# Broadcast of the mLSTM stabiliser rows moved into the MLA phase, with one buffer row per head in the y_b area

A Trainium2 kernel in raw Bass, reviewed for correctness before it was run.

## The reference

~~~python
import jax, jax.numpy as jnp
from jax import lax
import numpy as np
D_MODEL = 2048
BATCH = 1
SEQ = 256
DEPTH = 1
CHUNK = 64
Q_BLOCK = 128
N_MEM = 256
EPS = 1e-6
MLA_HEADS = 16
Q_LORA_RANK = 512
KV_LORA_RANK = 512
QK_NOPE_DIM = 128
QK_ROPE_DIM = 64
V_HEAD_DIM = 128
ROPE_BASE = 10000.0
MLA_WIDTH = MLA_HEADS * V_HEAD_DIM
MLSTM_HEADS = 8
MLSTM_QK_DIM = 128
MLSTM_V_DIM = 256
MLSTM_CONV = 4
MLSTM_QK_WIDTH = MLSTM_HEADS * MLSTM_QK_DIM
MLSTM_V_WIDTH = MLSTM_HEADS * MLSTM_V_DIM
CROSS_HEADS = 4
CROSS_HEAD_DIM = 128
CROSS_WIDTH = CROSS_HEADS * CROSS_HEAD_DIM
D_FF = 5632
FFN_CONV = 3
IN_SPLITS = (Q_LORA_RANK, KV_LORA_RANK, QK_ROPE_DIM,
             MLSTM_QK_WIDTH, MLSTM_QK_WIDTH, MLSTM_V_WIDTH, MLSTM_HEADS, MLSTM_HEADS, MLSTM_V_WIDTH,
             D_MODEL, D_MODEL)
IN_WIDTH = (Q_LORA_RANK + KV_LORA_RANK + QK_ROPE_DIM + 2 * MLSTM_QK_WIDTH + MLSTM_V_WIDTH
            + 2 * MLSTM_HEADS + MLSTM_V_WIDTH + 2 * D_MODEL)
kernel_name = "hybrid_mla_mlstm_gated_streaming_layer"
def rms_norm(x, g):
    xf = x.astype(jnp.float32)
    y = xf * lax.rsqrt(jnp.mean(xf * xf, axis=-1, keepdims=True) + EPS)
    return (y * g.astype(jnp.float32)).astype(x.dtype)
def causal_dwconv(x, w):
    k_width, s = w.shape[0], x.shape[1]
    xp = jnp.pad(x, ((0, 0), (k_width - 1, 0), (0, 0)))
    return sum(xp[:, j:j + s] * w[j] for j in range(k_width))
def rope_tables(positions):
    inv_freq = ROPE_BASE ** (-jnp.arange(0, QK_ROPE_DIM, 2, dtype=jnp.float32) / QK_ROPE_DIM)
    ang = positions.astype(jnp.float32)[..., None] * inv_freq
    return jnp.cos(ang), jnp.sin(ang)
def apply_rope(x, cos, sin):
    half = x.shape[-1] // 2
    x1, x2 = x[..., :half], x[..., half:]
    return jnp.concatenate([x1 * cos - x2 * sin, x2 * cos + x1 * sin], axis=-1).astype(x.dtype)
def mla_attention(z_qa, z_kv, z_kpe, cos, sin, g_qa, w_qb, g_kva, w_kvb,
                  g_qn_nope, g_qn_pe, g_kn_nope, g_kn_pe):
    b, s, _ = z_qa.shape
    q = (rms_norm(z_qa, g_qa) @ w_qb).reshape(b, s, MLA_HEADS, QK_NOPE_DIM + QK_ROPE_DIM)
    kv = (rms_norm(z_kv, g_kva) @ w_kvb).reshape(b, s, MLA_HEADS, QK_NOPE_DIM + V_HEAD_DIM)
    q_nope = rms_norm(q[..., :QK_NOPE_DIM], g_qn_nope)
    q_pe = apply_rope(rms_norm(q[..., QK_NOPE_DIM:], g_qn_pe), cos[:, :, None], sin[:, :, None])
    k_nope = rms_norm(kv[..., :QK_NOPE_DIM], g_kn_nope)
    v = kv[..., QK_NOPE_DIM:]
    k_pe = apply_rope(rms_norm(z_kpe, g_kn_pe), cos, sin)
    scale = (QK_NOPE_DIM + QK_ROPE_DIM) ** -0.5
    outs = []
    for j in range(s // Q_BLOCK):
        q0, q1 = j * Q_BLOCK, (j + 1) * Q_BLOCK
        k_end = q1
        sc = (jnp.einsum('bqhd,bkhd->bhqk', q_nope[:, q0:q1], k_nope[:, :k_end])
              + jnp.einsum('bqhr,bkr->bhqk', q_pe[:, q0:q1], k_pe[:, :k_end])).astype(jnp.float32) * scale
        q_chunk = (q0 + jnp.arange(Q_BLOCK)) // CHUNK
        k_chunk = jnp.arange(k_end) // CHUNK
        sc = jnp.where(k_chunk[None, :] <= q_chunk[:, None], sc, -jnp.inf)
        p = jax.nn.softmax(sc, axis=-1).astype(v.dtype)
        outs.append(jnp.einsum('bhqk,bkhd->bqhd', p, v[:, :k_end]))
    return jnp.concatenate(outs, axis=1).reshape(b, s, MLA_WIDTH)
def mlstm(zq, zk, zv, zi, zf, zo, conv_qk, b_if, g_hnorm):
    b, s, _ = zq.shape
    h_, dk, dv, l_ = MLSTM_HEADS, MLSTM_QK_DIM, MLSTM_V_DIM, CHUNK
    nc = s // l_
    qk = jax.nn.silu(causal_dwconv(jnp.concatenate([zq, zk], axis=-1), conv_qk))
    def to_chunks(t, d):
        return t.astype(jnp.float32).reshape(b, nc, l_, h_, d).transpose(1, 0, 3, 2, 4)
    q = to_chunks(qk[..., :MLSTM_QK_WIDTH], dk) * (dk ** -0.5)
    k = to_chunks(qk[..., MLSTM_QK_WIDTH:], dk)
    v = to_chunks(zv, dv)
    gates = (jnp.concatenate([zi, zf], axis=-1) + b_if).astype(jnp.float32)
    def gate_chunks(t):
        return t.reshape(b, nc, l_, h_).transpose(1, 0, 3, 2)
    log_i = gate_chunks(gates[..., :h_])
    bcum = jnp.cumsum(gate_chunks(jax.nn.log_sigmoid(gates[..., h_:])), axis=-1)
    causal = jnp.tril(jnp.ones((l_, l_), dtype=bool))
    def step(carry, inp):
        c_mat, n_vec, m = carry
        qc, kc, vc, bc, ic = inp
        logw = jnp.where(causal, bc[..., :, None] - bc[..., None, :] + ic[..., None, :], -jnp.inf)
        inter = bc + m[..., None]
        m_t = jnp.maximum(inter, jnp.max(logw, axis=-1))
        w_intra = jnp.exp(logw - m_t[..., None])
        w_inter = jnp.exp(inter - m_t)
        sc = jnp.einsum('bhtd,bhsd->bhts', qc, kc) * w_intra
        num = w_inter[..., None] * jnp.einsum('bhtd,bhde->bhte', qc, c_mat) + jnp.einsum('bhts,bhse->bhte', sc, vc)
        den = w_inter * jnp.einsum('bhtd,bhd->bht', qc, n_vec) + jnp.sum(sc, axis=-1)
        h = num / jnp.maximum(jnp.abs(den), jnp.exp(-m_t))[..., None]
        b_last = bc[..., -1]
        logu = b_last[..., None] - bc + ic
        m_new = jnp.maximum(b_last + m, jnp.max(logu, axis=-1))
        decay = jnp.exp(b_last + m - m_new)
        u = jnp.exp(logu - m_new[..., None])
        c_mat = decay[..., None, None] * c_mat + jnp.einsum('bhs,bhsd,bhse->bhde', u, kc, vc)
        n_vec = decay[..., None] * n_vec + jnp.einsum('bhs,bhsd->bhd', u, kc)
        return (c_mat, n_vec, m_new), h
    init = (jnp.zeros((b, h_, dk, dv), jnp.float32), jnp.zeros((b, h_, dk), jnp.float32),
            jnp.zeros((b, h_), jnp.float32))
    _, h = lax.scan(step, init, (q, k, v, bcum, log_i))
    h = h.transpose(1, 0, 3, 2, 4).reshape(b, s, h_, dv)
    h = rms_norm(h, g_hnorm).reshape(b, s, MLSTM_V_WIDTH).astype(zq.dtype)
    return h * jax.nn.sigmoid(zo)
def cross_attend(u, mm, wq_c, wk_c, wv_c, g_cq, g_ck, wo_c):
    b, s, _ = u.shape
    n_mem = mm.shape[1]
    q = rms_norm((u @ wq_c).reshape(b, s, CROSS_HEADS, CROSS_HEAD_DIM), g_cq)
    k = rms_norm((mm @ wk_c).reshape(b, n_mem, CROSS_HEADS, CROSS_HEAD_DIM), g_ck)
    v = (mm @ wv_c).reshape(b, n_mem, CROSS_HEADS, CROSS_HEAD_DIM)
    sc = jnp.einsum('bqhd,bkhd->bhqk', q, k).astype(jnp.float32) * (CROSS_HEAD_DIM ** -0.5)
    p = jax.nn.softmax(sc, axis=-1).astype(v.dtype)
    o = jnp.einsum('bhqk,bkhd->bqhd', p, v).reshape(b, s, CROSS_WIDTH)
    return o @ wo_c
def conv_glu_ffn(u, w_up, conv_ffn, b_conv_ffn, w_down):
    h = causal_dwconv(u @ w_up, conv_ffn) + b_conv_ffn
    return (jax.nn.silu(h[..., :D_FF]) * h[..., D_FF:]) @ w_down
def hybrid_layer(x, mem, cos, sin, g_mix, w_in, g_qa, w_qb, g_kva, w_kvb, g_qn_nope, g_qn_pe,
                 g_kn_nope, g_kn_pe, conv_qk, b_if, g_hnorm, p_a, p_b, w_out, g_cross, g_mem,
                 wq_c, wk_c, wv_c, g_cq, g_ck, wo_c, g_ffn, w_up, conv_ffn, b_conv_ffn, w_down):
    split_points = [int(p) for p in np.cumsum(IN_SPLITS)[:-1]]
    z = rms_norm(x, g_mix) @ w_in
    z_qa, z_kv, z_kpe, zq, zk, zv, zi, zf, zo, gate_a, gate_b = jnp.split(z, split_points, axis=-1)
    y_a = mla_attention(z_qa, z_kv, z_kpe, cos, sin, g_qa, w_qb, g_kva, w_kvb,
                        g_qn_nope, g_qn_pe, g_kn_nope, g_kn_pe)
    y_b = mlstm(zq, zk, zv, zi, zf, zo, conv_qk, b_if, g_hnorm)
    merged = jax.nn.sigmoid(gate_a) * (y_a @ p_a) + jax.nn.sigmoid(gate_b) * (y_b @ p_b)
    x = x + merged @ w_out
    x = x + cross_attend(rms_norm(x, g_cross), rms_norm(mem, g_mem), wq_c, wk_c, wv_c, g_cq, g_ck, wo_c)
    x = x + conv_glu_ffn(rms_norm(x, g_ffn), w_up, conv_ffn, b_conv_ffn, w_down)
    return x
def setup_inputs(seed: int = 0) -> dict:
    key = jax.random.key(seed)
    ks = iter(jax.random.split(key, 64))
    f32 = jnp.float32
    def w(shape, fan_in):
        return jax.random.normal(next(ks), (DEPTH,) + shape, f32) * (fan_in ** -0.5)
    def gain(shape):
        return 1.0 + 0.05 * jax.random.normal(next(ks), (DEPTH,) + shape, f32)
    x = jax.random.normal(next(ks), (BATCH, SEQ, D_MODEL), f32)
    mem = jax.random.normal(next(ks), (BATCH, N_MEM, D_MODEL), f32)
    offset = jax.random.randint(next(ks), (BATCH, 1), 0, 4096, dtype=jnp.int32)
    positions = (offset + jnp.arange(SEQ, dtype=jnp.int32)[None, :]).astype(jnp.int32)
    b_i = 0.1 * jax.random.normal(next(ks), (DEPTH, MLSTM_HEADS), f32)
    b_f = jnp.linspace(3.0, 6.0, MLSTM_HEADS, dtype=f32)[None, :] + 0.1 * jax.random.normal(next(ks), (DEPTH, MLSTM_HEADS), f32)
    return {
        "x": x,
        "mem": mem,
        "positions": positions,
        "g_mix": gain((D_MODEL,)),
        "w_in": w((D_MODEL, IN_WIDTH), D_MODEL),
        "g_qa": gain((Q_LORA_RANK,)),
        "w_qb": w((Q_LORA_RANK, MLA_HEADS * (QK_NOPE_DIM + QK_ROPE_DIM)), Q_LORA_RANK),
        "g_kva": gain((KV_LORA_RANK,)),
        "w_kvb": w((KV_LORA_RANK, MLA_HEADS * (QK_NOPE_DIM + V_HEAD_DIM)), KV_LORA_RANK),
        "g_qn_nope": gain((QK_NOPE_DIM,)),
        "g_qn_pe": gain((QK_ROPE_DIM,)),
        "g_kn_nope": gain((QK_NOPE_DIM,)),
        "g_kn_pe": gain((QK_ROPE_DIM,)),
        "conv_qk": w((MLSTM_CONV, 2 * MLSTM_QK_WIDTH), MLSTM_CONV),
        "b_if": jnp.concatenate([b_i, b_f], axis=-1),
        "g_hnorm": gain((MLSTM_HEADS, MLSTM_V_DIM)),
        "p_a": w((MLA_WIDTH, D_MODEL), MLA_WIDTH),
        "p_b": w((MLSTM_V_WIDTH, D_MODEL), MLSTM_V_WIDTH),
        "w_out": w((D_MODEL, D_MODEL), D_MODEL),
        "g_cross": gain((D_MODEL,)),
        "g_mem": gain((D_MODEL,)),
        "wq_c": w((D_MODEL, CROSS_WIDTH), D_MODEL),
        "wk_c": w((D_MODEL, CROSS_WIDTH), D_MODEL),
        "wv_c": w((D_MODEL, CROSS_WIDTH), D_MODEL),
        "g_cq": gain((CROSS_HEAD_DIM,)),
        "g_ck": gain((CROSS_HEAD_DIM,)),
        "wo_c": w((CROSS_WIDTH, D_MODEL), CROSS_WIDTH),
        "g_ffn": gain((D_MODEL,)),
        "w_up": w((D_MODEL, 2 * D_FF), D_MODEL),
        "conv_ffn": w((FFN_CONV, 2 * D_FF), FFN_CONV),
        "b_conv_ffn": 0.01 * jax.random.normal(next(ks), (DEPTH, 2 * D_FF), f32),
        "w_down": w((D_FF, D_MODEL), D_FF),
    }
def reference(x, mem, positions, g_mix, w_in, g_qa, w_qb, g_kva, w_kvb, g_qn_nope, g_qn_pe,
              g_kn_nope, g_kn_pe, conv_qk, b_if, g_hnorm, p_a, p_b, w_out, g_cross, g_mem,
              wq_c, wk_c, wv_c, g_cq, g_ck, wo_c, g_ffn, w_up, conv_ffn, b_conv_ffn, w_down):
    cos, sin = rope_tables(positions)
    for l in range(DEPTH):
        x = hybrid_layer(x, mem, cos, sin, g_mix[l], w_in[l], g_qa[l], w_qb[l], g_kva[l], w_kvb[l],
                         g_qn_nope[l], g_qn_pe[l], g_kn_nope[l], g_kn_pe[l], conv_qk[l], b_if[l],
                         g_hnorm[l], p_a[l], p_b[l], w_out[l], g_cross[l], g_mem[l], wq_c[l], wk_c[l],
                         wv_c[l], g_cq[l], g_ck[l], wo_c[l], g_ffn[l], w_up[l], conv_ffn[l],
                         b_conv_ffn[l], w_down[l])
    return x
_drawn_inputs = setup_inputs
def setup_inputs(seed=0):
    import zlib
    import numpy as np
    out = dict(_drawn_inputs(seed))
    spreads = {}
    factors = {'g_qa': 8.0,
     'g_kva': 8.0,
     'g_qn_nope': 8.0,
     'g_qn_pe': 8.0,
     'g_kn_nope': 8.0,
     'g_kn_pe': 8.0,
     'g_hnorm': 3.684,
     'g_cross': 8.0,
     'g_mem': 7.056,
     'g_cq': 8.0,
     'g_ck': 8.0,
     'b_conv_ffn': 54.561,
     'g_ffn': 8.0}
    for name, (base, spread) in spreads.items():
        noise = np.random.default_rng([zlib.crc32(name.encode()), seed]).standard_normal(out[name].shape)
        drawn = base * np.exp(spread * noise) if base else spread * noise
        out[name] = __import__('jax').numpy.asarray(drawn.astype(out[name].dtype))
    for name, factor in factors.items():
        out[name] = (out[name] * factor).astype(out[name].dtype)
    return out
~~~

## The kernel before

This version passed the check below.

Parts that the change does not touch are left out, as marked.

~~~python
import math
import numpy as np
from contextlib import ExitStack
import concourse.bass as bass
from concourse import mybir
F32 = mybir.dt.float32
F32R = mybir.dt.float32r
BF16 = mybir.dt.bfloat16
I32 = mybir.dt.int32
ALU = mybir.AluOpType
ACT = mybir.ActivationFunctionType
AX_X = mybir.AxisListType.X
P = 128
D = 2048
T = 256
TT = T // P
KC = D // P
HALF_ROOT = math.sqrt(0.5)
EPS = 1e-6
LORA = 512
LC = LORA // P
MLA_HEADS = 16
PAIRS = MLA_HEADS // 2
NOPE, ROPE = 128, 64
ROPE_BASE = 10000.0
MLA_SCALE = float(NOPE + ROPE) ** -0.5
ML_HEADS, ML_DK, ML_DV = 8, 128, 256
ML_SCALE = float(ML_DK) ** -0.5
CROSS_HEADS = 4
CROSS_SCALE = 128.0 ** -0.5
D_FF = 5632
FC = D_FF // P
CHUNK = 64
BLK = 512
NBLK = D // BLK
KPB = KC // 2
SLOTS = 4
N_NARROW = 2
G_QA = 0
G_NARROW = G_QA + KPB
G_KV = G_NARROW + N_NARROW
G_QK = G_KV + KPB
G_MLA = G_QK + KPB
MLA_PER = 2 + 2 + KPB
G_ML = G_MLA + PAIRS * MLA_PER
G_MERGE = G_ML + NBLK * KPB
G_WOUT = G_MERGE + 4 * NBLK * KPB - KPB
G_CK = G_WOUT + (NBLK - 1) * KPB
G_WOUTS = [G_WOUT, G_WOUT + KPB, G_WOUT + 2 * KPB, G_CK + KPB]
G_CQ = G_WOUTS[3] + KPB
G_CV = G_CQ + KPB
G_WO = G_CV + KPB
G_UP = G_WO + NBLK * 2
UP_ITER = D_FF // BLK
UP_PER = 2 * KPB
G_DOWN = G_UP + UP_ITER * UP_PER
QN = FC // 2
FAST_AT = ((4, 7, 10, 13, 15, 17, 19), (4, 7, 9, 12, 14, 17, 19))
FORMS = max(len(at) for at in FAST_AT)
# ... lines 60 to 63 left out
ORDER = [_order(at) for at in FAST_AT]
FAST = [(j, p, ORDER[j][p] // 2 - 1) for j in range(2) for p in FAST_AT[j]]
G_END = G_DOWN + FC * 2
N5, N7, N6, N3 = (slice(i * P, (i + 1) * P) for i in range(4))
COLS = {}
# ... lines 69 to 75 left out
NCOLS = _at
# ... lines 77 to 87 left out
def build(nc, x, x_t, mem, mem_by_feature, positions, cols_d, mats_d, stream, out):
    ctx = ExitStack()
    with ctx:
        def sb(name, shape, dt=F32):
            return ctx.enter_context(nc.sbuf_tensor(name, shape, dt))
        made = {}
        def sem(name):
            if name not in made:
                made[name] = ctx.enter_context(nc.semaphore(name))
            return made[name]
        def region(name, nbytes, *plans):
            res = {}
            for plan in plans:
                with ExitStack() as s:
                    for tname, shape, dt in plan:
                        res[tname] = s.enter_context(nc.sbuf_tensor(tname, shape, dt))
            ctx.enter_context(nc.sbuf_tensor(name, [P, nbytes // 4], F32))
            return res
        cols = sb("cols", [P, NCOLS])
        mats = sb("mats", [P, 5 * P])
        ident, rot = mats[:, 0:P], mats[:, P:2 * P]
        mean_nope, mean_pe, tri = mats[:, 2 * P:3 * P], mats[:, 3 * P:4 * P], mats[:, 4 * P:5 * P]
        tiny = sb("tiny", [P, 64])
        a_tok = sb("a_tok", [P, TT, 8])
        e_tok = sb("e_tok", [P, TT, 8])
        w_raw = sb("w_raw", [P, SLOTS, 1024])
        w_hi = sb("w_hi", [P, SLOTS, 1024], F32R)
        w_lo = sb("w_lo", [P, SLOTS, 1024], F32R)
        ur = region("u_ru", KC * 2 * T * 4, [("u", [P, KC, 2, T], F32R)],
                    [("u_hi", [P, 4, BLK], F32R), ("h_hi_b", [P, 12, 2, T], F32R)])
        u, u_hi, h_hi_b = (ur[n] for n in ("u", "u_hi", "h_hi_b"))
        rb = region("rb_rc", 2 * 32768,
                    [("y_a", [P, KC, 2, T], F32R), ("y_b", [P, KC, 2, T], F32R)],
                    [("rb_pad", [P, 8192], F32), ("qa_t", [P, LC, 2, T], F32R), ("kv_t", [P, LC, 2, T], F32R)],
                    [("mem_t", [P, KC, 2, T], F32R), ("mem_tok", [P, TT, D], F32), ("mem_raw", [P, KC, T], F32)],
                    [("rb_pad2", [P, 8192], F32), ("ck", [P, 4, T], F32), ("cv", [P, TT, BLK], F32),
                     ("cq", [P, 4, T], F32), ("c_sq", [P, 2, BLK], F32),
                     ("c_p", [P, 4, TT, T], F32), ("c_pt", [P, 4, TT, T], F32)],
                    [("h_ff", [P, FC, T], F32), ("n_hi_pad", [P, 7, BLK], F32), ("n_sum_b", [P, 3, BLK], F32)],
                    [("h_lo", [P, FC, T], F32R), ("n_hi", [P, 7, BLK], F32R), ("n_lo_b", [P, 3, BLK], F32R)])
        y_a, y_b, qa_t, kv_t, mem_t = rb["y_a"], rb["y_b"], rb["qa_t"], rb["kv_t"], rb["mem_t"]
        mem_tok, mem_raw, ck, cv, cq, c_sq, c_p, c_pt, h_ff, h_lo, n_hi, n_sum_b, n_lo_b = (
            rb[n] for n in ("mem_tok", "mem_raw", "ck", "cv", "cq", "c_sq", "c_p", "c_pt", "h_ff", "h_lo", "n_hi",
                            "n_sum_b", "n_lo_b"))
        DV1 = ML_DV + 2
        zv_b = TT * ML_HEADS * DV1 * 4
        zz = region(
            "zz", 16448 + 16384 + 24 * 1024,
            [("x0_t", [P, KC + KC * T], F32), ("x0_tok", [P, TT, D], F32)],
            [("zv_pad", [P, zv_b // 4], F32), ("lat_tok", [P, 2, TT, LORA], F32), ("kpx", [ROPE, 3, T], F32),
             ("zi8", [8, T], F32), ("zf8", [8, T], F32), ("g8a", [8, T], F32), ("g8b", [8, T], F32)],
            [("v_aug", [P, TT, ML_HEADS, DV1], F32), ("qk", [P, 16, T], F32),
             ("kpe", [P, 2, T], F32), ("ncm", [8, T], F32), ("cos_g", [P, TT, ROPE], F32),
             ("sin_g", [P, TT, ROPE], F32),
             ("gq", [P, 2, T], F32), ("gk", [P, 2, T], F32), ("gp", [P, T], F32),
             ("q_tok", [P, TT, 2, P], F32), ("k_tok", [P, TT, 2, P], F32),
             ("pe_n", [P, TT, 2, ROPE], F32), ("pe_tok", [P, TT, 2, ROPE], F32), ("pe_b", [P, TT, 2, ROPE], F32),
             ("v_pair", [P, TT, 2, P], F32), ("pr", [P, 2, 384], F32), ("prt", [P, 2, 384], F32),
             ("r0_bc", [P, 1, T], F32)],
            [("mpad", [P, zv_b // 4 + 16 * T], F32), ("k_st", [P, 2, T], F32), ("npad", [P, T], F32),
             ("sig", [P, TT, BLK], F32), ("v_st", [P, TT, 2, DV1], F32R), ("m_st", [P, 2, T], F32),
             ("w_ml", [P, 2, 384], F32), ("w_ml_hi", [P, 2, 384], F32R), ("hn", [P, 2, TT, T], F32),
             ("junk", [P, T], F32)],
            [("v_low", [P, TT, ML_HEADS, DV1], F32R), ("low_pad", [P, 16 * T + 3 * T + TT * BLK + 4 * DV1 + 2 * T], F32),
             ("w_low", [P, 2, 384], F32R)],
            [("mg_t", [P, KC, 2, T], F32R), ("mg_pad", [P, (zv_b + 16384 + 3072 - 32768) // 4], F32),
             ("mg_sig", [P, TT, BLK], F32), ("sgb", [P, TT, BLK], F32), ("mg_a", [P, TT, BLK], F32),
             ("mg", [P, TT, BLK], F32)],
            [("x_pad", [P, 4096], F32), ("yc", [P, 4, 2, T], F32R), ("x_pad2", [P, 2048], F32),
             ("x_tok", [P, TT, D], F32), ("x_sq", [P, TT, BLK], F32)],
            [("ua", [P, 4, T], F32), ("ub", [P, 4, T], F32), ("xa", [P, 4, T], F32), ("xb", [P, 4, T], F32)],
            [("dpad", [P, 4096], F32), ("u_sum", [P, 4, BLK], F32), ("r_diag", [P, TT, P], F32),
             ("r_bc", [P, 1, T], F32), ("dpad2", [P, 1024 + 512 + 4096], F32), ("n_sum_a", [P, 4, BLK], F32)],
            [("h_hi_c", [P, 8, 2, T], F32R), ("u_lo", [P, 4, BLK], F32R), ("dpad3", [P, 512], F32),
             ("h_hi_a", [P, 3, 2, T], F32R), ("dpad4", [P, 4096], F32), ("n_lo_a", [P, 4, BLK], F32R)])
        (x0_t, x0_tok, lat_tok, kpx, zi8, zf8, g8a, g8b, v_aug, qk, kpe, ncm, cos_g, sin_g, gq, gk, gp, q_tok,
         k_tok, pe_n, pe_tok, pe_b, v_pair, pr, prt, r0_bc, sig, k_st, m_st, w_ml, w_ml_hi, v_st, junk, v_low, w_low, hn, mg_t, sgb, mg_a, mg, x_sq, yc, x_tok, ua, ub, xa, xb, u_sum, r_diag, r_bc, n_sum_a, h_hi_c, u_lo, h_hi_a, n_lo_a) = (
            zz[n] for n in ("x0_t", "x0_tok", "lat_tok", "kpx", "zi8", "zf8", "g8a", "g8b", "v_aug", "qk", "kpe",
                            "ncm", "cos_g", "sin_g", "gq", "gk", "gp", "q_tok", "k_tok", "pe_n", "pe_tok", "pe_b",
                            "v_pair", "pr", "prt", "r0_bc",
                            "sig", "k_st", "m_st", "w_ml", "w_ml_hi", "v_st", "junk", "v_low", "w_low", "hn", "mg_t", "sgb", "mg_a", "mg", "x_sq", "yc",
                            "x_tok", "ua", "ub", "xa", "xb", "u_sum", "r_diag", "r_bc", "n_sum_a",
                            "h_hi_c", "u_lo", "h_hi_a", "n_lo_a"))
        cos_t, sin_t = (q_tok[:, t, :, :].rearrange("p h d -> p (h d)") for t in range(TT))
        m_rms, y_rms, r_rms = tiny[:, 0:12], tiny[:, 12:24], tiny[:, 40:52]
        r0_diag = k_tok
        z_qk = v_aug[:].rearrange("p t h d -> p (t h d)")[:, 12 * DV1:12 * DV1 + 4 * T].rearrange("p (m t) -> p m t", m=4)
        z_low = v_aug[:].rearrange("p t h d -> p (t h d)")[:, 8 * DV1:8 * DV1 + 4 * T].rearrange("p (m t) -> p m t", m=4)
        r_x0, eps_x0 = tiny[:, 62:64], tiny[:, 24:26]
        def x0_part(kc):
            return x0_t[:, KC + kc * T:KC + (kc + 1) * T], x0_t[:, kc:kc + 1]
        def by_token(a):
            return a.rearrange("p (t g) -> p t g", t=TT)
        def heads(a):
            return a.rearrange("p t (h d) -> p t h d", h=2)
        ps = ctx.enter_context(nc.psum_tensor("ps", [P, 8, BLK], F32))
        GEMM, ATT = 0, 4
        LAT_T = (GEMM + 2, ATT + 2)
        STORES = [(bank, (bank % 4) // 2, (2 * (bank // 4) + bank % 2) * BLK) for bank in range(4, 8)]
        def h_high(q):
            p = ORDER[0].index(q)
            home, first = (h_hi_a, 0) if p < 3 else (h_hi_b, 3) if p < 15 else (h_hi_c, 15)
            return home[:, p - first, :, :]
        def h_pair(tensor, q):
            return tensor[:, 2 * q:2 * q + 2, :]
        def n_low(i):
            return n_lo_a[:, i, :] if i < 4 else n_lo_b[:, i - 4, :]
        def pair_slots(w, s):
# ... lines 196 to 210 left out
        MEM_AT = {1: {3: 0, 5: 1, 7: 2}, 2: {1: 3, 2: 4, 3: 5, 5: 6, 6: 7}}
        block = ctx.enter_context(nc.Block())
        @block.sync
        def _(sp):
# ... lines 215 to 238 left out
            turns = G_END // SLOTS - 3
            with sp.Fori(0, turns) as j:
                for g in range(SLOTS):
                    sp.wait_ge(lo_made, SLOTS * j + (2 * SLOTS + g + 1))
                    sp.wait_ge(landed[g], 16)
                    sp.dma_start(w_raw[:, g, :],
                                 stream[bass.ds(SLOTS * j + (3 * SLOTS + g), 1)].rearrange("o p n -> p (o n)")
                                 ).then_inc(landed[g], 16)
            for g in range(G_END - G_END % SLOTS, G_END):
                sp.wait_ge(lo_made, g - SLOTS + 1)
                sp.dma_start(w_raw[:, g % SLOTS, :], stream[g]).then_inc(landed[g % SLOTS], 16)
            sp.wait_ge(sem("half_made"), 1)
            for t in range(TT):
                sp.dma_start(out[t * P:(t + 1) * P, 0:1024], x_tok[:, t, 0:1024]).then_inc(sem("stored"), 16)
            for i, (bank, t, at) in enumerate(STORES):
                sp.wait_ge(sem("out_made"), i + 1)
                sp.dma_start(out[t * P:(t + 1) * P, at:at + BLK], x_tok[:, t, at:at + BLK]
                             ).then_inc(sem("stored"), 16)
            sp.wait_ge(sem("stored"), 16 * (TT + len(STORES)))
        @block.gpsimd
        def _(pool):
            pool.wait_ge(landed[3], 48)
            pool.dma_start(mats[:], mats_d).then_inc(sem("consts_landed"), 16)
            pool.dma_start(cols[:], cols_d).then_inc(sem("consts_landed"), 16)
            pool.dma_start(gq[:, 0, :].bitcast(I32), positions.partition_broadcast(P)).then_inc(sem("consts_landed"), 16)
            pool.wait_ge(sem("kpe_made"), 3)
            pool.dma_start(kpe[ROPE:2 * ROPE, 1, :], kpe[0:ROPE, 0, :]).then_inc(sem("kpe_copied"), 16)
            pool.wait_ge(sem("mla_T"), 3 * PAIRS)
            for j in range(NBLK):
                if j:
                    pool.wait_ge(sem("ml_arg"), 4 * j)
                for i in range(2):
                    row = ncm[2 * j + i:2 * j + i + 1, :]
                    pool.dma_start(m_st[:, i, :], row.unsqueeze(1).broadcast_to([1, P, T])).then_inc(sem("m_landed"), 16)
            pool.wait_ge(w_used, G_WOUT)
            for i in range(2):
                pool.dma_start(mem_raw[:, KPB * i:KPB * (i + 1), :].rearrange("p k t -> p (k t)"),
                               mem_by_feature[:, KPB * i * T:KPB * (i + 1) * T]).then_inc(sem(f"memf_landed{i}"), 16)
            pool.wait_ge(sem("mg_lo"), 2 * NBLK)
            for t in range(TT):
                pool.dma_start(x_tok[:, t, :], x[t * P:(t + 1) * P, :]).then_inc(sem(f"x_again{t}"), 16)
            for t in range(TT):
                pool.dma_start(mem_tok[:, t, :], mem[t * P:(t + 1) * P, :]).then_inc(sem(f"mem_landed{t}"), 16)
        @block.tensor
        def _(pe):
            def by_tokens(pos, c, act, kc0, last_kc, banks, half_ready=False):
                s = pos.slot(c)
                for k in range(2):
                    kc = kc0 + k
                    if half_ready:
                        pe.wait_ge(sem("norm_lo"), kc + 1)
                    if k or not half_ready:
                        pe.wait_ge(lo_made, pos.n(c) + 1)
                    else:
                        pe.wait_ge(sem("x0_steps"), c + 2)
                    for t in range(TT):
                        a_hi, a_lo = (act[:, kc, half, t * P:(t + 1) * P] for half in (0, 1))
                        b_hi, b_lo = (w[:, s, k * BLK:(k + 1) * BLK] for w in (w_hi, w_lo))
                        o = ps[:, banks + t, :]
                        pe.matmul(o, a_hi, b_hi, start=(kc == 0), stop=False)
                        pe.matmul(o, a_hi, b_lo, start=False, stop=False)
# ... lines 300 to 351 left out
            for c in range(KPB):
                by_tokens(pos, G_KV + c, u, 2 * c, KC - 1, ATT + 2)
                if c == 1:
                    pe.wait_ge(sem("consts_landed"), 48)
                    pe.wait_ge(sem("r_diag"), TT)
                    spread(r0_diag[:, :, 0, :], ATT + 1)
                if c == 4:
# ... lines 359 to 387 left out
            def mla_pass(pos, it, filler):
# ... lines 389 to 416 left out
                for h in range(2):
                    for t in range(TT):
                        mm = pe.transpose(ps[:, A0, h * T + t * P:h * T + (t + 1) * P], q_tok[:, t, h, :], ident)
                mm.then_inc(sem("mla_T"), 1)
                fill(1)
                fill(2)
                pe.wait_ge(sem("mla_tok"), 4 * it + 3)
                for t in range(TT):
                    mm = pe.transpose(ps[:, A1, t * P:(t + 1) * P], pe_tok[:, t, :, :].rearrange("p h d -> p (h d)"),
                                      ident)
                mm.then_inc(sem("mla_T"), 1)
                pe.wait_ge(sem("mla_tok"), 4 * it + 4)
                pe.wait_ge(sem("v_made"), it + 1)
                for h in range(2):
                    for t in range(TT):
                        mm = pe.transpose(ps[:, A2, h * T + t * P:h * T + (t + 1) * P], k_tok[:, t, h, :], ident)
                mm.then_inc(sem("mla_T"), 1)
                fill(3)
                scores, probs_t = (A3, A1), (A0, A2)
# ... lines 436 to 558 left out
            def tok_T(pre, src, bank):
                pe.wait_ge(sem("c_tok"), ("ck", "cq").index(pre) + 1)
                for b in range(2):
                    for h in (2 * b, 2 * b + 1):
# ... lines 563 to 624 left out
            def up_pass(pos, first):
                for c in range(KPB):
# ... lines 627 to 631 left out
                    if first and c == 5:
                        pe.wait_ge(sem("r_diag"), 2 * TT)
                        spread(r_diag, ATT)
                if first:
                    pe.wait_ge(sem("r_bc"), 2)
                for c in range(KPB):
                    by_features_wide(pos, KPB + c, u, 2 * c, GEMM + 4)
# ... lines 639 to 658 left out
            def down_fast(j, p):
# ... lines 660 to 674 left out
                pe.wait_ge(lo_made, g + 1)
                three(e1, h_high(q)[:, 0, early], h_lo[:, k1, early], *weights(s0, right), begin, end).then_inc(w_used, 1)
                pe.wait_ge(lo_made, g + 2)
                three(c11, h_high(q)[:, 1, early], h_lo[:, k2, early], *weights(s1, left), False, False)
# ... lines 679 to 684 left out
                three(e6, *form(N6), *sums(2), begin, end)
                three(c21, h_high(q)[:, 1, late], h_lo[:, k2, late], *sums(3), False, False).then_inc(sem("fast_done"), 1)
            for j in range(2):
                for p in range(QN):
# ... lines 689 to 709 left out
        def _(act):
# ... lines 711 to 992 left out
            def merge_pass(pos, it, last):
                for c in range(2 * KPB):
                    split(pos, c)
                for t in range(TT):
                    act.activation(sgb[:, t, :], ps[:, GEMM + 2 + t, :], ACT.Sigmoid, scale=r_x0[:, t:t + 1]).then_inc(sem("sgb_made"), 1)
                for c in range(2 * KPB, 3 * KPB):
                    split(pos, c)
# ... lines 1000 to 1033 left out
            def tok_squares(pre, bank):
                act.activation(c_sq[:], ps[:, bank:bank + 2, :], ACT.Square).then_inc(sem("c_sqd"), 1)
            def tok_root(pre, rms):
                act.wait_ge(sem("c_mv"), ("ck", "cq").index(pre) + 1)
                act.activation(rms, rms, ACT.Sqrt).then_inc(sem("c_rt"), 1)
            for c in range(KPB):
# ... lines 1040 to 1087 left out
            act.wait_ge(sem("norm_r"), 2)
            act.activation(cv[:, 0, :], ps[:, GEMM + 2, :], ACT.Copy, scale=r_mem[:, 0:1]).then_inc(sem("cv_v"), 1)
            act.wait_ge(sem("c_pT"), 3)
            act.activation(c_pt[:, 2, :, :], ps[:, ATT + 2, :].rearrange("p (s t) -> p s t", s=TT),
# ... lines 1092 to 1118 left out
            def up_pass(pos, j, first, forms=None):
                for c in range(KPB):
# ... lines 1121 to 1132 left out
                    if first and c == 5:
                        act.wait_ge(sem("r_spread"), 2)
                        act.activation(r_bc[:, 0, :], ps[:, ATT, 0:T], ACT.Copy).then_inc(sem("r_bc"), 1)
                for c in range(KPB):
                    if c == 0:
# ... lines 1138 to 1141 left out
                    if c == 3:
                        act.wait_ge(sem("up_taps"), 16 * j + 8)
                        act.activation(ua[:], ua[:], ACT.Silu).then_inc(sem("up_silu"), 1)
            def forms_high(i):
                act.wait_ge(sem("n_sums"), 4 * i + 4)
                src = n_sum_a[:, bass.ds(i, 1), :] if i_home == 0 else n_sum_b[:, bass.ds(i - 4, 1), :]
                act.activation(n_hi[:, bass.ds(i, 1), :], src, ACT.Copy).then_inc(sem("n_high"), 1)
            def stage(p):
                q = ORDER[0][p]
                act.wait_ge(sem("h_made"), q // 2 + 1 if p < 15 else UP_ITER)
                act.activation(h_high(q), h_pair(h_ff, q), ACT.Copy).then_inc(sem("h_high"), 1)
            up_pass(Pos(G_UP), 0, True)
            up_pass(Pos(G_UP + UP_PER), 1, False)
# ... lines 1155 to 1187 left out
            for n in range(2 * QN):
# ... lines 1189 to 1197 left out
                if n % QN == FAST_AT[n // QN][-1] + 1:
                    act.wait_ge(sem("fast_done"), len(FAST_AT[0]) if n < QN else len(FAST))
                    act.activation(u_sum[:, 0, :], ps[:, 4 * (1 - n // QN), :], ACT.Copy).then_inc(sem("extras_read"), 1)
        @block.vector
        def _(dve):
# ... lines 1203 to 1254 left out
            TWO_PI = 2 * np.pi
# ... lines 1256 to 1258 left out
            BIG = 1.5 * 2.0 ** 23
            PI_IN = 3.1415925
            angle = prt[:, 0, 0:T]
            def angles():
# ... lines 1263 to 1272 left out
                step(TS(gk[:, 1, :], gk[:, 1, :], -PI_IN, PI_IN, ALU.max, ALU.min))
                TS(gk[:, 0, :], gk[:, 0, :], -PI_IN, PI_IN, ALU.max, ALU.min).then_inc(sem("small_made"), 1)
            def x0_stats():
                dve.wait_ge(sem("norm_ss"), TT)
# ... lines 1277 to 1279 left out
            def x0_root():
# ... lines 1281 to 1284 left out
                for t in range(TT):
                    TS(r0_diag[:, t, 0, :], ident, r_x0[:, t:t + 1], float(P), ALU.mult, ALU.mult
                       ).then_inc(sem("r_diag"), 1)
            def latent_mean(i):
                dve.wait_ge(sem("lat_ss"), TT * (i + 1))
# ... lines 1290 to 1308 left out
            dve.wait_ge(w_used, G_NARROW + N_NARROW)
            dve.wait_ge(sem("r_bc"), 1)
            TTo(gp[:], ps[:, ATT, 0:T], r0_bc[:, 0, :], ALU.mult).then_inc(sem("small_made"), 1)
            for c in range(KPB):
                split(pos, G_KV + c)
# ... lines 1314 to 1363 left out
            def scale_qk(i):
# ... lines 1365 to 1367 left out
                step(TTo(z_qk, ps[:, GEMM:GEMM + 4, 0:T], z_low, ALU.add))
                TTo(z_qk, z_qk, r0_bc[:].broadcast_to([P, 4, T]), ALU.mult).then_inc(sem("z_made"), 1)
            def conv_tap(i, tap):
                dve.wait_ge(sem("cv_first"), 4 * i + 4)
# ... lines 1372 to 1374 left out
                for m in range(4):
                    row = 4 * i + m
                    STT(qk[:, row, lag:T], z_qk[:, m, 0:T - lag], col("conv_qk", 16 * i + (4 * m + tap)),
                        qk[:, row, lag:T], ALU.mult, ALU.add).then_inc(sem("cv_taps"), 1)
            dve.wait_ge(w_used, G_QK + KPB)
            scale_qk(0)
            def mla_pass(pos, it, taps=None):
# ... lines 1382 to 1394 left out
                dve.wait_ge(sem("sqq_made"), it + 1)
                dve.tensor_reduce(m[:, :, 0:2], heads(prt[:, :, 0:T]), AX_X, ALU.add).then_inc(rp, 1)
                dve.tensor_reduce(m[:, :, 2:4], heads(prt[:, :, T:384]), AX_X, ALU.add).then_inc(rp, 1)
                dve.wait_ge(rp, n + 2)
                TS(m[:, :, 0:2], m[:, :, 0:2], 1.0 / NOPE, EPS, ALU.mult, ALU.add).then_inc(sem("ms_made"), 1)
# ... lines 1400 to 1402 left out
                inverse_root(0, 4, 3)
                TTo(pe_n[:], heads(ps[:, ATT:ATT + 2, T:384]), rms(2, ROPE), ALU.mult).then_inc(rp, 1)
                TTo(q_tok[:], heads(ps[:, ATT:ATT + 2, 0:T]), rms(0, P), ALU.mult).then_inc(sem("mla_tok"), 1)
                split(pos, 3)
                dve.wait_ge(sem("sqk_made"), it + 1)
                dve.tensor_reduce(m[:, :, 4:6], heads(pr[:, :, 0:T]), AX_X, ALU.add).then_inc(rp, 1)
                dve.wait_ge(rp, n + 7)
                TS(m[:, :, 4:6], m[:, :, 4:6], 1.0 / NOPE, EPS, ALU.mult, ALU.add).then_inc(sem("ms_made"), 1)
# ... lines 1411 to 1423 left out
                inverse_root(4, 6, 11)
                TTo(k_tok[:], heads(ps[:, ATT + 2:ATT + 4, 0:T]), rms(4, P), ALU.mult).then_inc(sem("mla_tok"), 1)
                split(pos, 5)
                split(pos, 6)
                dve.wait_ge(sem("mla_T"), 3 * it + 3)
                TS(gk[:].rearrange("p h t -> p (h t)"), ps[:, ATT + 2, :], g_qk, None, ALU.mult
                   ).then_inc(sem("gk_made"), 1)
# ... lines 1431 to 1454 left out
                    conv_tap(taps, 2)
                split(pos, 9)
                if taps is not None:
                    conv_tap(taps, 1)
                dve.wait_ge(sem("pT"), 2 * it + 2)
                dve.wait_ge(sem("pt_1"), it + 1)
                dve.tensor_copy(prt[:, 0, :], ps[:, ATT, 0:384]).then_inc(sem("pt_ready"), 2)
                split(pos, 10)
                if taps is not None:
                    conv_tap(taps, 0)
                split(pos, 11)
                dve.wait_ge(sem("ya_hi"), it + 1)
                TTo(y_a[:, pair_rows(it), 1, :], ps[:, ATT + 3, :].rearrange("p (h t) -> p h t", h=2),
                    y_a[:, pair_rows(it), 0, :].bitcast(F32), ALU.subtract).then_inc(sem("ya_lo"), 1)
                if taps is not None and taps < 3:
                    scale_qk(taps + 1)
            dve.wait_ge(sem("tables"), 4)
            for j in range(4):
                mla_pass(Pos(G_MLA + j * MLA_PER), j, taps=j)
            dve.wait_ge(sem("cv_taps"), 48)
            dve.memset(v_aug[:, :, :, ML_DV:DV1], 1.0)
            with dve.Fori(0, 3) as j:
                mla_pass(Pos(G_MLA + 4 * MLA_PER, j, MLA_PER), j + 4)
            mla_pass(Pos(G_MLA + 7 * MLA_PER), 7)
            def exponents(j):
                dve.wait_ge(sem("m_landed"), 32 * j + 32)
                for i in range(2):
                    TS(w_ml[:, i, 0:T], m_st[:, i, :], a_tok[:, 0, bass.ds(2 * j + i, 1)], 0.0, ALU.add, ALU.min
                       ).then_inc(sem("ml_arg"), 1)
                    TS(w_ml[:, i, T:T + P], m_st[:, i, P:T], a_tok[:, 1, bass.ds(2 * j + i, 1)], 0.0, ALU.add,
                       ALU.min).then_inc(sem("ml_arg"), 1)
            def triangles(j):
                for i in range(2):
                    dve.wait_ge(sem("ml_w"), 4 * j + (i + 1))
                    for d in (0, T):
                        TTo(w_ml[:, i, d:d + P], w_ml[:, i, d:d + P], tri, ALU.mult).then_inc(sem("ml_formed"), 1)
            def values_low(j):
                dve.wait_ge(sem("kv_staged"), 2 * j + 2)
                two = slice(2 * j, 2 * j + 2)
                TTo(v_low[:, :, two, :], v_aug[:, :, two, :], v_st[:].bitcast(F32), ALU.subtract)
            def head_lows(j):
                for i in range(2):
                    dve.wait_ge(sem("yb_hi"), 4 * j + 2 * (i + 1))
                    for half in range(2):
                        k = 2 * i + half
                        STT(y_b[:, bass.ds(4 * j + k, 1), 1, :].rearrange("p o t -> p (o t)"),
                            ps[:, ATT + 2 + i, half * T:(half + 1) * T], dcol("g_hnorm", 4 * j + k),
                            y_b[:, bass.ds(4 * j + k, 1), 0, :].bitcast(F32).rearrange("p o t -> p (o t)"),
                            ALU.mult, ALU.subtract).then_inc(sem("yb_lo"), 1)
            def mlstm_pass(pos, j):
                dve.wait_ge(sem("ml_scored"), j + 1)
                for i in range(2):
                    dve.wait_ge(sem("ml_formed"), 6 * j + 2 * (i + 1))
                    STT(w_ml[:, i, :], ps[:, ATT + i, 0:384], ML_SCALE, w_ml[:, i, :], ALU.mult, ALU.mult
                        ).then_inc(sem("ml_formed"), 1)
                split(pos, 0)
                if j:
# ... lines 1512 to 1537 left out
                for i in range(2):
                    for t in range(TT):
                        k = 2 * i + t
                        STT(hn[:, i, t, :], hn[:, i, t, :], tiny[:, 52 + k:53 + k],
                            sig[:, t, i * ML_DV:(i + 1) * ML_DV], ALU.mult, ALU.mult).then_inc(sem("yb_tok"), 1)
                split(pos, 5)
                if j < NBLK - 1:
# ... lines 1545 to 1553 left out
            exponents(0)
            dve.wait_ge(sem("attended"), PAIRS)
            triangles(0)
            values_low(0)
            for j in range(NBLK):
                mlstm_pass(Pos(G_ML + j * KPB), j)
            def merge_pass(pos, it, last):
# ... lines 1561 to 1563 left out
                for t in range(TT):
                    TTo(mg_a[:, t, :], ps[:, GEMM + t, :], sig[:, t, :], ALU.mult).then_inc(sem("mg_parts"), 1)
                for c in range(KPB, 3 * KPB):
                    split(pos, c)
                dve.wait_ge(sem("sgb_made"), TT * it + TT)
                for t in range(TT):
                    TTo(mg[:, t, :], ps[:, ATT + t, :], sgb[:, t, :], ALU.mult).then_inc(sem("mg_parts"), 1)
                dve.wait_ge(sem("mg_parts"), 2 * TT * it + 2 * TT)
                TTo(mg[:], mg[:], mg_a[:], ALU.add).then_inc(sem("mg_made"), 1)
                if not last:
                    for c in range(3 * KPB, 3 * KPB + 4):
# ... lines 1575 to 1618 left out
            def tok_norm(pre, rms, bank, dst):
                dve.wait_ge(sem("c_rt"), ("ck", "cq").index(pre) + 1)
                step(dve.reciprocal(rms, rms))
                TTo(dst.rearrange("p (g d) -> p g d", d=P), by_head(ps[:, bank:bank + 2, :]),
                    rms.unsqueeze(2).broadcast_to([P, 8, P]), ALU.mult).then_inc(sem("c_tok"), 1)
            for c in range(KPB):
                split(Pos(G_CK), c)
# ... lines 1626 to 1629 left out
            STT(k_rms.rearrange("p (t h) -> p t h", t=TT), k_rms.rearrange("p (t h) -> p t h", t=TT), 1.0 / P,
                eps_mem.unsqueeze(2).broadcast_to([P, TT, CROSS_HEADS]), ALU.mult, ALU.add).then_inc(sem("c_mv"), 1)
            for c in range(KPB):
                split(Pos(G_WOUTS[3]), c)
# ... lines 1634 to 1646 left out
            STT(q_rms.rearrange("p (t h) -> p t h", t=TT), q_rms.rearrange("p (t h) -> p t h", t=TT), 1.0 / P,
                eps_x1.unsqueeze(2).broadcast_to([P, TT, CROSS_HEADS]), ALU.mult, ALU.add).then_inc(sem("c_mv"), 1)
            split(Pos(G_CV), 0)
            tok_norm("cq", q_rms, ATT + 2, cq_tok)
# ... lines 1651 to 1673 left out
            dve.wait_ge(w_used, G_CV + KPB)
            TS(cv[:, 1, :], ps[:, GEMM + 3, :], r_mem[:, 1:2], None, ALU.mult).then_inc(sem("cv_v"), 1)
            split(Pos(G_CV), 7)
            for b in range(2):
                dve.wait_ge(sem("yc_hi"), b + 1)
                TTo(yc[:, 2 * b:2 * b + 2, 1, :], ps[:, GEMM + 2 + b, :].rearrange("p (h t) -> p h t", h=2),
                    yc[:, 2 * b:2 * b + 2, 0, :].bitcast(F32), ALU.subtract).then_inc(sem("yc_lo"), 1)
            for n in range(NBLK):
                for c in range(2):
# ... lines 1683 to 1694 left out
            def x2_scale():
                dve.wait_ge(sem("norm_rt"), 3)
                step(dve.reciprocal(tiny[:, 6:8], tiny[:, 4:6]))
                for t in range(TT):
                    TS(r_diag[:, t, :], ident, tiny[:, 6 + t:7 + t], float(P), ALU.mult, ALU.mult
                       ).then_inc(sem("r_diag"), 1)
            def up_sum(j, half, xs):
                dve.wait_ge(sem("up_low"), 2 * j + (half + 1))
                TTo(xs[:], ps[:, 4 * half:4 * half + 4, 0:T], xs[:], ALU.add).then_inc(sem("up_sum"), 1)
            def up_scale(j, half, xs):
                dve.wait_ge(sem("r_bc"), 2)
                dve.wait_ge(sem("up_sum"), 2 * j + (half + 1))
                TTo(xs[:], xs[:], r_bc[:].broadcast_to([P, 4, T]), ALU.mult).then_inc(sem("up_x"), 1)
            def up_tap(tap, j, half, xs, dst):
                dve.wait_ge(sem("up_first"), 8 * j + (4 * half + 4))
# ... lines 1710 to 1715 left out
            def up_gate(j):
                rows = bass.ds(4 * j, 4) if not isinstance(j, int) else slice(4 * j, 4 * j + 4)
                dve.wait_ge(sem("up_taps"), 16 * j + 16)
                dve.wait_ge(sem("up_silu"), j + 1)
                TTo(h_ff[:, rows, :], ua[:], ub[:], ALU.mult).then_inc(sem("h_made"), 1)
            def up_pass(pos, j, first, forms=None):
                for c in range(KPB):
# ... lines 1723 to 1760 left out
            def forms_low(i):
                dve.wait_ge(sem("n_high"), i + 1)
                src, dst = ((n_sum_a[:, bass.ds(i, 1), :], n_lo_a[:, bass.ds(i, 1), :]) if i_home == 0 else
                            (n_sum_b[:, bass.ds(i - 4, 1), :], n_lo_b[:, bass.ds(i - 4, 1), :]))
                TTo(dst, src, n_hi[:, bass.ds(i, 1), :].bitcast(F32), ALU.subtract).then_inc(sem("n_low"), 1)
            def stage(p):
                q = ORDER[0][p]
                dve.wait_ge(sem("h_high"), p + 1)
                TTo(h_pair(h_lo, q), h_pair(h_ff, q), h_high(q).bitcast(F32), ALU.subtract).then_inc(sem("h_low"), 1)
            up_pass(Pos(G_UP), 0, True)
            up_pass(Pos(G_UP + UP_PER), 1, False)
# ... lines 1772 to 1782 left out
            def fast_sums(n):
# ... lines 1784 to 1799 left out
                dve.wait_ge(sem("u_sums"), 3 * i + 1)
                TTo(u_sum[:, 2, :], u_sum[:, 0, :], b22, ALU.add).then_inc(sem("u_sums"), 1)
                dve.wait_ge(sem("u_sums"), 3 * i + 2)
                TTo(u_sum[:, 3, :], u_sum[:, 2, :], b21, ALU.add).then_inc(sem("u_sums"), 1)
                dve.wait_ge(sem("u_sums"), 3 * i + 3)
            def down_split(n):
# ... lines 1806 to 1825 left out
            def extra_sums(j):
# ... lines 1827 to 1838 left out
                xs = x_tok[:, :, 1024 * j:1024 * (j + 1)]
                TTo(xs, xs, u_sum[:].rearrange("p (t n) c -> p t (n c)", t=TT), ALU.add).then_inc(sem("half_sums"), 1)
            for n in range(2 * QN):
                if n == 0:
# ... lines 1843 to 1868 left out
def lay_out(i):
# ... lines 1870 to 1941 left out
    for name in ("g_qn_pe", "g_kn_pe"):
        put(name, np.tile(np.asarray(i[name])[0], 2))
    pe_gain = np.asarray(i["g_qn_pe"])[0]
    put("g_qn_swap", np.tile(np.concatenate([pe_gain[ROPE // 2:], pe_gain[:ROPE // 2]]), 2))
    inv = f(ROPE_BASE) ** (-np.arange(0, ROPE, 2, dtype=f) / f(ROPE))
    put("inv_freq", np.tile(inv.astype(f), 4))
# ... lines 1948 to 1970 left out
def kernel(**inputs):
# ... lines 1972 to 1975 left out
    for name, a in lay_out(inputs).items():
        a = np.ascontiguousarray(a)
        arrays[f"in_{name}"] = a
        args.append(nc.dram_tensor(f"in_{name}", a.shape, mybir.dt.from_np(a.dtype), kind="ExternalInput").ap())
    out = nc.dram_tensor("out", (T, D), F32, kind="ExternalOutput").ap()
# ... lines 1981 to 1984 left out
~~~

## The change

The mLSTM phase needs each head's row of `ncm` spread over 128 partitions. Previously this went through a two-row `m_st`, refilled once per head pair. The change gives `m_st` one row per head and places it over the last quarter of `y_b`, which stays unused until the last mLSTM pass. The GpSimd queue can then issue one broadcast per MLA pass, so that all eight rows are on chip when `exponents` wants them and no refill waits on `ml_arg`.

~~~diff
--- before.py
+++ after.py
@@ -118,17 +118,18 @@
         u, u_hi, h_hi_b = (ur[n] for n in ("u", "u_hi", "h_hi_b"))
         rb = region("rb_rc", 2 * 32768,
                     [("y_a", [P, KC, 2, T], F32R), ("y_b", [P, KC, 2, T], F32R)],
                     [("rb_pad", [P, 8192], F32), ("qa_t", [P, LC, 2, T], F32R), ("kv_t", [P, LC, 2, T], F32R)],
+                    [("m_pad", [P, 4 * 2 * T * 7], F32), ("m_st", [P, ML_HEADS, T], F32)],
                     [("mem_t", [P, KC, 2, T], F32R), ("mem_tok", [P, TT, D], F32), ("mem_raw", [P, KC, T], F32)],
                     [("rb_pad2", [P, 8192], F32), ("ck", [P, 4, T], F32), ("cv", [P, TT, BLK], F32),
                      ("cq", [P, 4, T], F32), ("c_sq", [P, 2, BLK], F32),
                      ("c_p", [P, 4, TT, T], F32), ("c_pt", [P, 4, TT, T], F32)],
                     [("h_ff", [P, FC, T], F32), ("n_hi_pad", [P, 7, BLK], F32), ("n_sum_b", [P, 3, BLK], F32)],
                     [("h_lo", [P, FC, T], F32R), ("n_hi", [P, 7, BLK], F32R), ("n_lo_b", [P, 3, BLK], F32R)])
         y_a, y_b, qa_t, kv_t, mem_t = rb["y_a"], rb["y_b"], rb["qa_t"], rb["kv_t"], rb["mem_t"]
-        mem_tok, mem_raw, ck, cv, cq, c_sq, c_p, c_pt, h_ff, h_lo, n_hi, n_sum_b, n_lo_b = (
-            rb[n] for n in ("mem_tok", "mem_raw", "ck", "cv", "cq", "c_sq", "c_p", "c_pt", "h_ff", "h_lo", "n_hi",
+        m_st, mem_tok, mem_raw, ck, cv, cq, c_sq, c_p, c_pt, h_ff, h_lo, n_hi, n_sum_b, n_lo_b = (
+            rb[n] for n in ("m_st", "mem_tok", "mem_raw", "ck", "cv", "cq", "c_sq", "c_p", "c_pt", "h_ff", "h_lo", "n_hi",
                             "n_sum_b", "n_lo_b"))
         DV1 = ML_DV + 2
         zv_b = TT * ML_HEADS * DV1 * 4
         zz = region(
@@ -144,9 +145,9 @@
              ("pe_n", [P, TT, 2, ROPE], F32), ("pe_tok", [P, TT, 2, ROPE], F32), ("pe_b", [P, TT, 2, ROPE], F32),
              ("v_pair", [P, TT, 2, P], F32), ("pr", [P, 2, 384], F32), ("prt", [P, 2, 384], F32),
              ("r0_bc", [P, 1, T], F32)],
             [("mpad", [P, zv_b // 4 + 16 * T], F32), ("k_st", [P, 2, T], F32), ("npad", [P, T], F32),
-             ("sig", [P, TT, BLK], F32), ("v_st", [P, TT, 2, DV1], F32R), ("m_st", [P, 2, T], F32),
+             ("sig", [P, TT, BLK], F32), ("v_st", [P, TT, 2, DV1], F32R), ("m_gap", [P, 2, T], F32),
              ("w_ml", [P, 2, 384], F32), ("w_ml_hi", [P, 2, 384], F32R), ("hn", [P, 2, TT, T], F32),
              ("junk", [P, T], F32)],
             [("v_low", [P, TT, ML_HEADS, DV1], F32R), ("low_pad", [P, 16 * T + 3 * T + TT * BLK + 4 * DV1 + 2 * T], F32),
              ("w_low", [P, 2, 384], F32R)],
@@ -160,13 +161,13 @@
              ("r_bc", [P, 1, T], F32), ("dpad2", [P, 1024 + 512 + 4096], F32), ("n_sum_a", [P, 4, BLK], F32)],
             [("h_hi_c", [P, 8, 2, T], F32R), ("u_lo", [P, 4, BLK], F32R), ("dpad3", [P, 512], F32),
              ("h_hi_a", [P, 3, 2, T], F32R), ("dpad4", [P, 4096], F32), ("n_lo_a", [P, 4, BLK], F32R)])
         (x0_t, x0_tok, lat_tok, kpx, zi8, zf8, g8a, g8b, v_aug, qk, kpe, ncm, cos_g, sin_g, gq, gk, gp, q_tok,
-         k_tok, pe_n, pe_tok, pe_b, v_pair, pr, prt, r0_bc, sig, k_st, m_st, w_ml, w_ml_hi, v_st, junk, v_low, w_low, hn, mg_t, sgb, mg_a, mg, x_sq, yc, x_tok, ua, ub, xa, xb, u_sum, r_diag, r_bc, n_sum_a, h_hi_c, u_lo, h_hi_a, n_lo_a) = (
+         k_tok, pe_n, pe_tok, pe_b, v_pair, pr, prt, r0_bc, sig, k_st, w_ml, w_ml_hi, v_st, junk, v_low, w_low, hn, mg_t, sgb, mg_a, mg, x_sq, yc, x_tok, ua, ub, xa, xb, u_sum, r_diag, r_bc, n_sum_a, h_hi_c, u_lo, h_hi_a, n_lo_a) = (
             zz[n] for n in ("x0_t", "x0_tok", "lat_tok", "kpx", "zi8", "zf8", "g8a", "g8b", "v_aug", "qk", "kpe",
                             "ncm", "cos_g", "sin_g", "gq", "gk", "gp", "q_tok", "k_tok", "pe_n", "pe_tok", "pe_b",
                             "v_pair", "pr", "prt", "r0_bc",
-                            "sig", "k_st", "m_st", "w_ml", "w_ml_hi", "v_st", "junk", "v_low", "w_low", "hn", "mg_t", "sgb", "mg_a", "mg", "x_sq", "yc",
+                            "sig", "k_st", "w_ml", "w_ml_hi", "v_st", "junk", "v_low", "w_low", "hn", "mg_t", "sgb", "mg_a", "mg", "x_sq", "yc",
                             "x_tok", "ua", "ub", "xa", "xb", "u_sum", "r_diag", "r_bc", "n_sum_a",
                             "h_hi_c", "u_lo", "h_hi_a", "n_lo_a"))
         cos_t, sin_t = (q_tok[:, t, :, :].rearrange("p h d -> p (h d)") for t in range(TT))
         m_rms, y_rms, r_rms = tiny[:, 0:12], tiny[:, 12:24], tiny[:, 40:52]
@@ -262,15 +263,12 @@
             pool.dma_start(cols[:], cols_d).then_inc(sem("consts_landed"), 16)
             pool.dma_start(gq[:, 0, :].bitcast(I32), positions.partition_broadcast(P)).then_inc(sem("consts_landed"), 16)
             pool.wait_ge(sem("kpe_made"), 3)
             pool.dma_start(kpe[ROPE:2 * ROPE, 1, :], kpe[0:ROPE, 0, :]).then_inc(sem("kpe_copied"), 16)
-            pool.wait_ge(sem("mla_T"), 3 * PAIRS)
-            for j in range(NBLK):
-                if j:
-                    pool.wait_ge(sem("ml_arg"), 4 * j)
-                for i in range(2):
-                    row = ncm[2 * j + i:2 * j + i + 1, :]
-                    pool.dma_start(m_st[:, i, :], row.unsqueeze(1).broadcast_to([1, P, T])).then_inc(sem("m_landed"), 16)
+            for h in range(ML_HEADS):
+                pool.wait_ge(sem("mla_T"), 3 * h + 2)
+                row = ncm[h:h + 1, :]
+                pool.dma_start(m_st[:, h, :], row.unsqueeze(1).broadcast_to([1, P, T])).then_inc(sem("m_landed"), 16)
             pool.wait_ge(w_used, G_WOUT)
             for i in range(2):
                 pool.dma_start(mem_raw[:, KPB * i:KPB * (i + 1), :].rearrange("p k t -> p (k t)"),
                                mem_by_feature[:, KPB * i * T:KPB * (i + 1) * T]).then_inc(sem(f"memf_landed{i}"), 16)
@@ -1478,11 +1476,11 @@
             mla_pass(Pos(G_MLA + 7 * MLA_PER), 7)
             def exponents(j):
                 dve.wait_ge(sem("m_landed"), 32 * j + 32)
                 for i in range(2):
-                    TS(w_ml[:, i, 0:T], m_st[:, i, :], a_tok[:, 0, bass.ds(2 * j + i, 1)], 0.0, ALU.add, ALU.min
+                    TS(w_ml[:, i, 0:T], m_st[:, 2 * j + i, :], a_tok[:, 0, bass.ds(2 * j + i, 1)], 0.0, ALU.add, ALU.min
                        ).then_inc(sem("ml_arg"), 1)
-                    TS(w_ml[:, i, T:T + P], m_st[:, i, P:T], a_tok[:, 1, bass.ds(2 * j + i, 1)], 0.0, ALU.add,
+                    TS(w_ml[:, i, T:T + P], m_st[:, 2 * j + i, P:T], a_tok[:, 1, bass.ds(2 * j + i, 1)], 0.0, ALU.add,
                        ALU.min).then_inc(sem("ml_arg"), 1)
             def triangles(j):
                 for i in range(2):
                     dve.wait_ge(sem("ml_w"), 4 * j + (i + 1))
~~~

## The check

The check is the build for the chip, then a run in the instruction-level simulator with its race detector on. The run must end, and the outputs must be finite and agree with the reference within bounds. The ways it can end:

A. it passes
B. a data race: two accesses to the same memory (SBUF, PSUM or DRAM) that nothing orders, a PSUM bank conflict among them
C. a semaphore race: a wait that different increments can meet, or an increment or clear that is not ordered with a wait and can change what the wait sees
D. deadlock or hang: instructions wait on each other for ever, whether the build finds the cycle, the simulator stops, or the run times out
E. NaN or inf turns up in an output or on the way
F. wrong values: finite, but they differ from the reference by more than the check allows
G. a read of memory that was never written or still holds another tile's data, or an access out of bounds
H. the build refuses the kernel: no space, an operand or instruction that the hardware rules do not allow, or a check of the builder such as low-precision accumulation
I. the chip stops the program with an error

## The review, before the run

**Space.** `m_pad` is 4·2·256·7 = 14336 floats (57344 bytes) and `m_st` is 8·256 floats (8192 bytes). Together they make exactly the 65536 bytes of `rb_rc`. `m_gap` keeps the old hole in `zz`, so `w_ml` and its neighbours do not move.

**Aliases of the new `m_st` (bytes 57344–65536).**
- `qa_t` and `kv_t` end at byte 49152, and `y_a` ends at 32768. MLA does not touch the new place.
- `y_b` rows 12–15 are exactly these bytes. They are written only in mLSTM pass 3. `exponents(3)` precedes pass 3's products on the Vector queue, and pass 3's outputs depend on those products.
- `mem_raw` covers it too, but its DMA waits for `w_used >= G_WOUT`, which lies after the merge. Safe.

**Source.** `ncm` sits under `npad` in the mLSTM plan, so it stays intact. The first DMA now needs `ncm` by `mla_T >= 2` instead of 24. The PE reaches that only after `mla_tok` of pass 0, which the Vector queue raises after its pre-MLA work. The writer of `ncm` is not shown. Its inputs `zi8`…`g8b` lie under `qk` rows 11–14, which the convolution overwrites during the MLA passes, so it very likely runs before them.

**Lost ordering.** The old chain `mla_T` 24 → DMA → `m_landed` also stood in front of `exponents(0)`. `w_ml` overlays `pe_n`, `pe_tok`, `pe_b` and 8 floats of `v_pair`. The Vector engine itself waits for `mla_T` at `3 * it + 3`, then for `ya_hi` of pass 7, which should follow the attention products. Nothing appears to be lost.

**Counts.** `mla_T` rises 3 per pass to 24, and the largest wait on GpSimd is 3·7+2 = 23. `m_landed` ends at 128 and the last wait is 128. GpSimd owes MLA nothing after `kpe_copied`, so there is no deadlock.

**Indexing.** `exponents(j)` has a Python integer `j`, so `m_st[:, 2 * j + i, :]` is static and picks the right head. Shapes are as before.

**Least trusted: `m_landed`.** The old code issued the pair for `j` only after `pool.wait_ge(sem("ml_arg"), 4 * j)`. That is raised by `exponents(j-1)`, which had already waited for all earlier increments. At the wait for 32 only two DMAs existed, so 32 meant both had landed.

Now eight DMAs add 16 each to one semaphore. Between two issues there is only `pool.wait_ge(sem("mla_T"), 3 * h + 2)`. That is PE progress and says nothing about DMA h−1 having landed.

When the Vector engine reaches `dve.wait_ge(sem("m_landed"), 32 * j + 32)` with j = 0, up to eight increments may be pending. The value 32 can come from heads 0 and 1, from 1 and 2, or from partial counts of several. The waits for 64 and 96 have the same flaw, and only 128 is unambiguous.

The DMA page of the Trainium skill says that transfers on one queue are not completion-ordered. It asks for one semaphore per transfer in flight rather than one per stream.

The surrounding code follows this rule: `memf_landed{i}`, `x_again{t}` and `mem_landed{t}` are separate, `consts_landed` is seen waited at its full 48, and `stored` at its total. In a timed run each row probably lands long before its use, so the values would be right. A detector that works by ordering still sees a wait which different increments can meet. The same gap could instead be reported as a data race on `m_st`. It would pass only if the detector treats one queue's DMAs as ordered.

A repair is `pool.wait_ge(sem("m_landed"), 16 * h)` before each issue after the first.

A 25%, B 7%, C 60%, D 1%, E 1%, F 2%, G 2%, H 1%, I 1%

Forecast: C

## The result

The version failed with a semaphore race.

~~~text
SemaphoreRace: DVE (I-9757) waits for semaphore $122 m_landed >= 32, which can be met by Pool (I-161) (incremented it to 16), Pool (I-163) (incremented it to 32) and also by Pool (I-173) (incremented it to 112), Pool (I-175) (incremented it to 128): on hardware the wait may pass after either.
~~~

## The repair

A later version passed the same check. Against the failing version:

~~~diff
--- before.py
+++ after.py
@@ -1469,19 +1469,19 @@
             dve.wait_ge(sem("tables"), 4)
             for j in range(4):
                 mla_pass(Pos(G_MLA + j * MLA_PER), j, taps=j)
             dve.wait_ge(sem("cv_taps"), 48)
             dve.memset(v_aug[:, :, :, ML_DV:DV1], 1.0)
             with dve.Fori(0, 3) as j:
                 mla_pass(Pos(G_MLA + 4 * MLA_PER, j, MLA_PER), j + 4)
             mla_pass(Pos(G_MLA + 7 * MLA_PER), 7)
             def exponents(j):
-                dve.wait_ge(sem("m_landed"), 32 * j + 32)
+                dve.wait_ge(sem("m_landed"), 16 * ML_HEADS)
                 for i in range(2):
                     TS(w_ml[:, i, 0:T], m_st[:, 2 * j + i, :], a_tok[:, 0, bass.ds(2 * j + i, 1)], 0.0, ALU.add, ALU.min
                        ).then_inc(sem("ml_arg"), 1)
                     TS(w_ml[:, i, T:T + P], m_st[:, 2 * j + i, P:T], a_tok[:, 1, bass.ds(2 * j + i, 1)], 0.0, ALU.add,
                        ALU.min).then_inc(sem("ml_arg"), 1)
             def triangles(j):
                 for i in range(2):
                     dve.wait_ge(sem("ml_w"), 4 * j + (i + 1))
                     for d in (0, T):
~~~

## Why

**The lines.** The change issues eight broadcasts on the GpSimd queue, each with `.then_inc(sem("m_landed"), 16)`. Between two of them stands only `pool.wait_ge(sem("mla_T"), 3 * h + 2)`. That semaphore counts finished groups of transposes on the PE, three per pass. It says when the next broadcast may be issued, and nothing about whether the previous one has landed. The reader keeps its old threshold: `dve.wait_ge(sem("m_landed"), 32 * j + 32)`.

**The arithmetic.** Of the four trips of `exponents`, only j = 0 waits for 32, so the wait in the message is the one in `exponents(0)`. The Pool numbers I-161, I-163, I-173 and I-175, with values 16, 32, 112 and 128, fit eight increments spaced two instruction numbers apart. By that count I-161 and I-163 are heads 0 and 1, and I-173 and I-175 are heads 6 and 7.

Before the DVE reaches this wait, its own `mla_T` wait of pass 7 asks for 3·7+3 = 24. The largest threshold on the Pool side is 23. All eight broadcasts may therefore be issued and still in flight. Any two complete increments make 32, and so do partial counts of several DMAs. A pass at 32 does not show that rows 0 and 1 of `m_st` are in place.

**Why the earlier version was clean.** It used the same semaphore and the same thresholds. The pair for j > 0 was issued only after `pool.wait_ge(sem("ml_arg"), 4 * j)`. `exponents(j-1)` raises `ml_arg` after its own `m_landed` wait, so at most two transfers were pending and each threshold was the full sum of all increments issued by then. Giving each head its own row made that wait needless for buffer reuse. It had also kept the count unambiguous, and it was removed with nothing in its place.

**The repair.** One line changes: `dve.wait_ge(sem("m_landed"), 16 * ML_HEADS)`. Eight increments of 16 make 128, and nothing short of all of them reaches it, so passing the wait means that every row has landed. This is a cure and not a silencing, because each read of `m_st` now follows the completion of its own row's DMA.

It should cost little. The last broadcast becomes eligible at `mla_T` 23, just before the 24 that the DVE waits for anyway, and from j = 1 on the wait is already met. The cost was not measured.

**Lines without a part in it.** `m_pad`, `m_gap`, the move of `m_st` into the `y_b` area, the changed tuples and the index `2 * j + i` all stay in the passing version. So do the `mla_T` waits on Pool.

**Not settled.** The message names heads 6 and 7 as the alternatives and leaves out heads 2 to 5; nothing shown explains that choice. The waits for 64 and 96 are ambiguous by the same reasoning, but the message reports only the wait for 32. A wait for `16 * h` before each later issue should also work; it was not run.

## On a chip

It can do harm: the DMA page of the Trainium skill says that transfers in flight on one semaphore can fill each other's count, and reports stale partitions seen on trn2 from that cause. Here `exponents(0)` would read old bytes in rows 0 or 1 of `m_st` and form wrong weights. Those rows are issued early in the MLA phase, so the code suggests the bad order would be rare; no chip run is shown.

## The review in hindsight

The forecast was right. The deciding step was to ask how many transfers can be pending when the threshold is tested: "Now eight DMAs add 16 each to one semaphore", set against the old version, where "only two DMAs existed". Following the removed `ml_arg` wait back to `exponents(j-1)` showed that it had limited the transfers in flight as well as protecting the buffer.

The proposed repair should work, but it was larger than needed. The review states that "only 128 is unambiguous" but then offers an added wait on Pool. Its own sentence already held the one-line repair that passed: wait for the full 128 in every call.

## What to carry to other kernels

When a change deepens a buffer and drops the wait that guarded its reuse, check what else that wait ordered; it may have been what kept a shared DMA semaphore readable. For each wait on such a semaphore, add up every increment that may have been issued by that moment, landed or in flight: a threshold below that sum does not say which transfers have landed, unless each later transfer is issued only after the earlier ones are known to have landed. Either wait for the full total, as the passing version does, or give each transfer in flight its own semaphore, as the DMA page of the Trainium skill advises.
